# A change to a kernel

A Trainium2 kernel in Tile. Each change is traced through the code before it is run; then its result is given, and at the end why.

## The inputs

From the reference program:

~~~python
D_MODEL = 1024
BATCH = 1
SEQ = 512
DEPTH = 2
HEAD_DIM = 64
BLOCK_Q = 128
NORM_EPS = 1e-6
MLA_HEADS = 8
MLA_Q_RANK = 256
MLA_KV_RANK = 128
MLA_NOPE = 64
MLA_ROPE = 32
MLA_V = 64
ROPE_BASE = 10000.0
DIFF_HEADS = 4
DIFF_QK = 64
DIFF_V = 2 * DIFF_QK
DIL_CONFIGS = ((128, 1), (512, 4), (2048, 16))
DIL_GROUPS = len(DIL_CONFIGS)
DIL_HEADS_PER_GROUP = 4
SB_HEADS = 4
D_FF = 2816
CONV_WIDTH = 3
EVEN_SPLITS = (MLA_Q_RANK, MLA_KV_RANK, MLA_ROPE,
               DIFF_HEADS * 2 * DIFF_QK, DIFF_HEADS * 2 * DIFF_QK, DIFF_HEADS * DIFF_V)
EVEN_IN = sum(EVEN_SPLITS)
EVEN_OUT = MLA_HEADS * MLA_V + DIFF_HEADS * DIFF_V
DIL_QKV = DIL_GROUPS * DIL_HEADS_PER_GROUP * HEAD_DIM
SB_QKV = SB_HEADS * HEAD_DIM
ODD_SPLITS = (DIL_QKV, DIL_QKV, DIL_QKV, SB_QKV, SB_QKV, SB_QKV)
ODD_IN = sum(ODD_SPLITS)
ODD_OUT = DIL_HEADS_PER_GROUP * HEAD_DIM + SB_QKV
N_EVEN = (DEPTH + 1) // 2
N_ODD = DEPTH // 2
kernel_name = "hybrid_mla_diff_dilated_stickbreak_convffn"
def setup_inputs(seed: int = 0) -> dict:
    key = jax.random.key(seed)
    ks = iter(jax.random.split(key, 32))
    def nrm(shape, scale):
        return jax.random.normal(next(ks), shape, jnp.float32) * scale
    def gain(shape):
        return 1.0 + nrm(shape, 0.05)
    D = D_MODEL
    return {
        "x": nrm((BATCH, SEQ, D), 1.0),
        "ev_pre_g": gain((N_EVEN, D)),
        "ev_w_in": nrm((N_EVEN, D, EVEN_IN), D ** -0.5),
        "ev_cq_g": gain((N_EVEN, MLA_Q_RANK)),
        "ev_w_uq": nrm((N_EVEN, MLA_Q_RANK, MLA_HEADS * (MLA_NOPE + MLA_ROPE)), MLA_Q_RANK ** -0.5),
        "ev_ckv_g": gain((N_EVEN, MLA_KV_RANK)),
        "ev_w_ukv": nrm((N_EVEN, MLA_KV_RANK, MLA_HEADS * (MLA_NOPE + MLA_V)), MLA_KV_RANK ** -0.5),
        "ev_lam_q1": nrm((N_EVEN, DIFF_QK), 0.1),
        "ev_lam_k1": nrm((N_EVEN, DIFF_QK), 0.1),
        "ev_lam_q2": nrm((N_EVEN, DIFF_QK), 0.1),
        "ev_lam_k2": nrm((N_EVEN, DIFF_QK), 0.1),
        "ev_subln_g": gain((N_EVEN, DIFF_V)),
        "ev_w_out": nrm((N_EVEN, EVEN_OUT, D), EVEN_OUT ** -0.5),
        "ev_post_g": gain((N_EVEN, D)),
        "od_pre_g": gain((N_ODD, D)),
        "od_w_in": nrm((N_ODD, D, ODD_IN), D ** -0.5),
        "od_w_out": nrm((N_ODD, ODD_OUT, D), ODD_OUT ** -0.5),
        "od_post_g": gain((N_ODD, D)),
        "ffn_pre_g": gain((DEPTH, D)),
        "ffn_w_up": nrm((DEPTH, D, 2 * D_FF), D ** -0.5),
        "ffn_conv_w": nrm((DEPTH, CONV_WIDTH, 2 * D_FF), CONV_WIDTH ** -0.5),
        "ffn_conv_b": nrm((DEPTH, 2 * D_FF), 0.01),
        "ffn_w_down": nrm((DEPTH, D_FF, D), D_FF ** -0.5),
        "ffn_post_g": gain((DEPTH, D)),
    }
def setup_inputs(seed=0):
    import zlib
    import numpy as np
    out = dict(_drawn_inputs(seed))
    spreads = {}
    factors = {'ev_cq_g': 7.048,
     'ev_ckv_g': 3.572,
     'ev_lam_q2': 15.49,
     'ev_lam_k2': 56.303,
     'ffn_conv_b': 4.863,
     'ev_lam_q1': 8.0,
     'ev_lam_k1': 8.0,
     'ev_subln_g': 4.455}
    for name, (base, spread) in spreads.items():
        noise = np.random.default_rng([zlib.crc32(name.encode()), seed]).standard_normal(out[name].shape)
        drawn = base * np.exp(spread * noise) if base else spread * noise
        out[name] = __import__('jax').numpy.asarray(drawn.astype(out[name].dtype))
    for name, factor in factors.items():
        out[name] = (out[name] * factor).astype(out[name].dtype)
    return out
~~~

## The kernel

This version passes the check below. Parts that the changes do not touch are left out, as marked.

~~~python
import math
from contextlib import ExitStack
import numpy as np
import concourse.bass as bass
import concourse.tile as tile
from concourse import mybir
F32 = mybir.dt.float32
F32R = mybir.dt.float32r
BF16 = mybir.dt.bfloat16
AF = mybir.ActivationFunctionType
ALU = mybir.AluOpType
PSUM = bass.MemoryType.PSUM
SYNC = mybir.DependencyInfo(mybir.DependencyClass.Sync, mybir.DependencyReason.DATA)
P = 128
S = 512
D = 1024
NT = S // P
KD = D // P
EPS = 1e-6
BIG = 1e30
FF = 2816
NF = FF // P
HF = NF // 2
LAM_INIT = 0.8 - 0.6 * math.exp(0.0)
WARM = 16
TURN = 4
ORDER = (3, 2, 1, 0)
LATER = (0, 1, 2, 3, 4, 5, 6, 7, 10, 8, 9)
PAIRED = [f for k in range(HF) for f in (k, HF + k)]
TAIL = 4
class Weights:
    def __init__(self, nc, pool, units, depth, raw_pool=None):
        self.nc, self.pool, self.units, self.depth = nc, pool, units, depth
        self.raw_pool = raw_pool or pool
        self.raws, self.made, self.pos = [], [], 0
    def load(self):
        src, w = self.units[len(self.raws)]
        raw = self.raw_pool.tile([P, 1024], F32, tag="wraw", name="wraw", bufs=3)
        self.nc.sync.dma_start(raw[:, :w], src)
        self.raws.append(raw)
# ... lines 41 to 49 left out
        raw, self.raws[n] = self.raws[n], None
# ... lines 51 to 53 left out
    def pair(self):
        return (self.pool.tile([P, 1024], F32R, tag="wh", name="wh"),
                self.pool.tile([P, 1024], F32R, tag="wl", name="wl"))
    def split(self, h, l, raw, w):
        self.nc.scalar.copy(h[:, :w], raw[:, :w])
        self.nc.vector.tensor_tensor(l[:, :w], raw[:, :w], h[:, :w].bitcast(F32), ALU.subtract)
    def ahead(self, n):
        while len(self.made) < min(len(self.units), n):
            self._emit()
    def next(self):
        self.ahead(self.pos + self.depth)
        r = self.made[self.pos]
        self.made[self.pos] = None
        self.pos += 1
        return r
def trunk(tc, A, out):
    nc = tc.nc
    PE, ACT, DVE, POOL = nc.tensor, nc.scalar, nc.vector, nc.gpsimd
    with ExitStack() as top:
        cst = top.enter_context(tc.tile_pool(name="cst", bufs=1))
        glob = top.enter_context(tc.tile_pool(name="glob", bufs=1))
        wpool = top.enter_context(tc.tile_pool(name="wpool", bufs=5))
        chp = top.enter_context(tc.tile_pool(name="chp", bufs=2))
        gap = top.enter_context(tc.tile_pool(name="gap", bufs=1))
        GAP = 24
        def spacer(pool, w):
            POOL.memset(pool.tile([P, w], F32, tag="spacer", name="spacer", bufs=1)[:, 0:1], 0.0)
        pp = top.enter_context(tc.tile_pool(name="pp", bufs=1, space=PSUM))
        BANKS = {"a": 3, "s": 2, "t": 1, "o": 1, "n": 1}
        def bank(tag, name, *shape):
            t = pp.tile([P, S], F32, tag=tag, name=name, bufs=BANKS[tag])
            if not shape:
                return t[:]
            n = math.prod(shape)
            names = "abc"[:len(shape)]
            return t[:, :n].rearrange(f"p ({' '.join(names)}) -> p {' '.join(names)}",
                                      **dict(zip(names, shape)))
        dpool = top.enter_context(tc.tile_pool(name="dram", bufs=1, space=bass.MemoryType.DRAM))
        tc_dram = [dpool.tile([S, D], F32, tag=f"spill{n}", name=f"spill{n}") for n in range(2)]
        X = [glob.tile([P, D], F32, tag=f"X{i}", name=f"X{i}") for i in range(NT)]
        lead = cst.tile([P, 80], F32, tag="lead", name="lead")
        POOL.memset(lead[:, 0:1], 0.0)
        ident = cst.tile([P, P], F32, tag="ident", name="ident")
        epst = cst.tile([P, 4], F32, tag="epst", name="epst")
        mhalf = cst.tile([P, 4], F32, tag="mhalf", name="mhalf")
        spacer(gap, GAP)
        def load_x(i):
            nc.sync.dma_start(X[i][:], A["x"][i * P:(i + 1) * P, :])
        load_x(3)
        zero = chp.tile([P, P], F32, tag="s", name="zero")
        DVE.memset(zero[:], 0.0)
        warm = bank("o", "warm")
        for _ in range(WARM):
# ... lines 107 to 109 left out
        def ffn_units(layer):
            return ([(A["ffn_w_up"][layer, f, z], 1024) for f in range(NF) for z in range(2)]
                    + [lambda n=n: down[layer](n) for n in range(4 * HF)])
# ... lines 113 to 130 left out
        W = Weights(nc, wpool, units, 5)
        def gain(name, row):
            g = glob.tile([P, D], F32, tag="gain", name="gain", bufs=2)
            nc.sync.dma_start(g[:], A[name][row:row + 1, :].partition_broadcast(P))
            return g
        def split(h, l, src):
            ACT.copy(h, src)
            DVE.tensor_tensor(l, src, h.bitcast(F32), ALU.subtract)
        def rstd(ms, more=None):
            n = ms.shape[1]
            v = chp.tile([P, 4], F32, tag="rv", name="rv", bufs=4)
            r = chp.tile([P, 4], F32, tag="rr", name="rr", bufs=4)
            POOL.tensor_tensor(v[:, :n], ms, epst[:, :n], ALU.add)
            if more is not None:
                POOL.tensor_tensor(v[:, :n], v[:, :n], more, ALU.add)
            POOL.tensor_tensor(r[:, :n], v[:, :n], mhalf[:, :n], ALU.pow)
            return r
        def mean_square(src):
            w = src.shape[1]
            junk = chp.tile([P, D], BF16, tag="junk", name="junk", bufs=1)
            ms = chp.tile([P, 1], F32, tag="ms", name="ms", bufs=4)
            ACT.activation(junk[:, :w], src, AF.Square, scale=w ** -0.5, accum_out=ms[:])
            return rstd(ms[:])
        def new_xnT():
            return (glob.tile([P, KD, S], F32R, tag="xh", name="xh"),
                    glob.tile([P, KD, S], F32R, tag="xl", name="xl"))
        def normalise(i, g, xnT, tags, xn=None):
            r = mean_square(X[i][:])
            if xn is None:
                xn = chp.tile([P, D], F32, tag="s", name="xn")
            for c in (slice(0, S), slice(S, D)):
                DVE.scalar_tensor_tensor(xn[:, c], X[i][:, c], r[:, 0:1], g[:, c], ALU.mult, ALU.mult)
            return turned(i, xnT, tags, xn)
        def turned(i, xnT, tags, xn):
            def turn():
                for n, k0 in enumerate((0, 4)):
                    tp = bank(tags[n], "tp", 4, P)
                    for k in range(4):
                        PE.transpose(tp[:, k], xn[:, (k0 + k) * P:(k0 + k + 1) * P], ident[:])
                    d = (slice(None), slice(k0, k0 + 4), slice(i * P, (i + 1) * P))
                    split(xnT[0][d], xnT[1][d], tp)
            return turn
        def part_of(t, ms, n, a, g, between=None, dve_first=False):
# ... lines 174 to 178 left out
            def product():
                DVE.tensor_tensor(o, a, g[:, c], ALU.mult)
            if dve_first:
                product()
            junk = chp.tile([P, D], BF16, tag="junk", name="junk", bufs=1)
# ... lines 184 to 188 left out
        def begin(pool=None, tag="s"):
            return ((pool or chp).tile([P, D], F32, tag=tag, name="t", **({"bufs": 2} if tag in ("z", "sp") else {})),
                    begin_sum())
        def begin_sum():
            return chp.tile([P, 2], F32, tag="ms", name="ms2", bufs=4)
        def residual(i, parts, g, dst=None, at=None):
            t, ms = at or begin()
            last = 0 if parts[1] is None else 1
            for n in (1 - last, last):
                if parts[n] is not None:
                    part_of(t, ms, n, parts[n], g)
            r = rstd(ms[:, 1 - last:2 - last], ms[:, last:last + 1])
            if dst is None:
                DVE.scalar_tensor_tensor(X[i][:], t[:], r[:, 0:1], X[i][:], ALU.mult, ALU.add)
                return t
            store(i, t, r, dst)
        def store(i, t, r, dst):
            for q, c in ((nc.sync, slice(0, S)), (nc.scalar if i == 1 else nc.sync, slice(S, D))):
                DVE.scalar_tensor_tensor(t[:, c], t[:, c], r[:, 0:1], X[i][:, c], ALU.mult, ALU.add)
                q.dma_start(dst[i * P:(i + 1) * P, c], t[:, c])
        def mm3(o, lh, ll, rh, rl, first, last, more=False):
            PE.matmul(o, lh, rh, start=first, stop=False, skip_group_check=more)
            PE.matmul(o, lh, rl, start=False, stop=False, skip_group_check=more)
            PE.matmul(o, ll, rh, start=False, stop=last, skip_group_check=more)
# ... lines 213 to 225 left out
        def row_product(acc, terms, first, last, halves=(0, 1)):
            for half in halves:
                c = slice(half * S, half * S + S)
                for n, (lh, ll, wh, wl) in enumerate(terms):
                    mm3(acc[half], lh, ll, wh[:, c], wl[:, c], first and n == 0, last and n == len(terms) - 1)
        def down_weights(layer, sp, g_tile, t2):
            src = A["ffn_w_down"][layer]
            held = {}
            lo, hi = slice(0, S), slice(S, 2 * S)
            def sub(o, a, b):
                DVE.tensor_tensor(o, a, b, ALU.subtract)
            def add(o, a, b):
                DVE.tensor_tensor(o, a, b, ALU.add)
            def raw(pool, tag, k, c=slice(0, 2 * S)):
                r = pool.tile([P, 1024], F32, tag=tag, name="wraw", bufs=3)
                nc.sync.dma_start(r[:, :c.stop - c.start], src[k, :, c])
                return r
            def unit(n):
                if n < 2 * HF:
# ... lines 245 to 254 left out
                    else:
                        b = held.pop(k)
                        if k == 3:
                            t = glob.tile([P, KD, S], F32, tag="xh", name="t2")
# ... lines 259 to 272 left out
                else:
                    h, l = g_tile()
                    W.split(h, l, held.pop(k), S)
                return h, l
            return unit
        def ffn(layer, xnT, pending, final):
            with ExitStack() as es:
                fp = es.enter_context(tc.tile_pool(name=f"fp{layer}", bufs=1, reuse_waits="tile"))
                sp = es.enter_context(tc.tile_pool(name=f"fs{layer}", bufs=3, reuse_waits="tile"))
                cw = fp.tile([P, NF, 2, 4], F32, tag="cw", name="cw")
                nc.sync.dma_start(cw[:], A["ffn_conv"][layer])
                g_tile = lambda: (fp.tile([P, 1024], F32R, tag="gh", name="gh", bufs=HF),
                                  fp.tile([P, 1024], F32R, tag="gl", name="gl", bufs=HF))
# ... lines 286 to 289 left out
                xh, xl = xnT
                w4 = [W.next() for _ in range(4)]
                u4 = [bank(tag, "u") for tag in "ssot"]
                for half in (1, 0):
                    t = slice(half * 2 * P, (half + 1) * 2 * P)
                    for k in range(KD):
                        if half and pending and k in ((2, 6) if len(pending) > 1 else (6,)):
                            pending.pop(0)()
                        wh, wl = w4[k // 2]
                        for c in range(4):
# ... lines 300 to 303 left out
                def home(key):
                    if key not in homes:
                        pool, tag = {"X": (glob, key), "g": (glob, "gain"), "s": (chp, "s"), "x": (glob, "xl")}[key[0]]
                        if key == "xl":
                            homes[key] = pool.tile([P, KD, S], F32, tag=tag, name="hold")[:].rearrange("p a b -> p (a b)")
                            t2.update({j: homes[key][:, 1024 + j * S:1024 + (j + 1) * S] for j in range(3)})
                        else:
                            homes[key] = pool.tile([P, 1024], F32, tag=tag, name="hold", bufs=2 if key[0] in "gs" else 1)
                    return homes[key]
                whole = {3: "X3", 4: "X2", 5: "X1", 6: "X0", 10: "xl", 0: "g0", 1: "g1", 8: "s0", 9: "s1"}
                parts = {7: ("X3", "X2", "X1"), 2: ("g0", "g1", "s0")}
                def blocks(k):
                    if k in whole:
                        v = home(whole[k])[:].rearrange("p (a b) -> p a b", b=P)
                        return v[:, 1:4:2], v[:, 0:4:2], v[:, 4:6]
                    return [home(n)[:, 768:].rearrange("p (a b) -> p a b", b=P) for n in parts[k]]
                y1 = None
                for n, f in enumerate(PAIRED):
                    y = sp.tile([P, 2, S], F32, tag="y", name="y")
# ... lines 323 to 325 left out
                    for z in range(2):
                        if n < 2:
                            u = u4[2 * n + z]
                        else:
                            u = bank("as"[z], "u")
                            wh, wl = W.next()
                            for k in range(KD):
                                b = slice(k * P, (k + 1) * P)
# ... lines 334 to 363 left out
                def product(m, s, g, at, w, half, first, last, more=False, part=slice(0, S)):
                    t = slice(at * P, (at + 1) * P)
                    c = slice(half * S + part.start, half * S + part.stop)
                    mm3(bk[m, s][:, part], g[0][:, t], g[1][:, t], w[0][:, c], w[1][:, c], first, last, more)
                later = []
                def split_later():
                    k = LATER[len(later)]
                    g = g_tile()
                    if k in whole:
                        split(g[0][:, :768], g[1][:, :768], home(whole[k])[:, :768])
                    else:
                        vs = [x[:].rearrange("p (a b) -> p a b", b=P) for x in g]
                        for at, src in zip((slice(1, 4, 2), slice(0, 4, 2), slice(4, 6)), hold[k]):
                            split(vs[0][:, at], vs[1][:, at], src)
                    later.append(g)
                for k in range(HF):
                    w1, w2 = W.next(), W.next()
                    for s in range(2):
                        g = early[k]
# ... lines 383 to 390 left out
                uu = sp.tile([P, 2, S], F32, tag="y", name="uu")
# ... lines 392 to 395 left out
                PLAN = {"a": (lambda s: 3 - 2 * s, 0, 0), "b": (lambda s: 5 - s, 0, 1), "c": (lambda s: 2 - 2 * s, 1, 0)}
                def later_product(m, s, n, ws, part=slice(0, S)):
                    at, w, half = PLAN[m]
                    fresh = part.start > 0 and n == HF - TAIL
                    product(m, s, later[n], at(s), ws[w], half, fresh, n == HF - 1, not part.start, part)
                early_q = []
                for n in range(HF - TAIL):
                    ws = [W.next(), W.next()]
                    if len(later) < HF:
                        split_later()
                    for s in range(2):
# ... lines 407 to 416 left out
                    if n == 5:
                        for i in ORDER:
                            X[i] = glob.tile([P, D], F32, tag=f"X{i}", name=f"X{i}")
                            nc.sync.dma_start(X[i][:], spill[i * P:(i + 1) * P, :])
                while len(later) < HF:
                    split_later()
                ws = [[W.next(), W.next()] for _ in range(TAIL)]
                nx = None if final else new_xnT()
                turns = []
                if final:
                    with tc.manual_schedule(engines={DVE.engine, ACT.engine, POOL.engine}):
                        def bank_done(m, s, part=slice(0, S)):
                            for n in range(TAIL):
                                later_product(m, s, HF - TAIL + n, ws[n], part)
                            return bk[m, s]
                        def c_half(s, between=None):
                            part_of(*early_q[s], 0, (uu[:, s], bank_done("c", s)), g_post, between)
                            return 2 - 2 * s, early_q[s][0], rstd(early_q[s][1][:, 1:2], early_q[s][1][:, 0:1])
# ... lines 435 to 445 left out
                        v = chp.tile([P, 4], F32, tag="rv", name="rv", bufs=4)
# ... lines 447 to 458 left out
                        r = chp.tile([P, 4], F32, tag="rr", name="rr", bufs=4)
# ... lines 460 to 462 left out
                def close(i, cs, at=None):
                    turns.append(normalise(i, g_next, nx, "tn", residual(i, cs, g_post, None, at)))
                for s in range(2):
                    for m in "abc":
# ... lines 467 to 470 left out
                        if m == "c":
                            close(2 - 2 * s, ((uu[:, s], bk["c", s]), None), early_q[s])
                        if len(turns) > 1 and s == 1 and m != "c":
                            turns.pop(0)()
                return nx, turns
        def even():
            with ExitStack() as es:
                ap = es.enter_context(tc.tile_pool(name="ea", bufs=1, reuse_waits="tile"))
                dqk = [ap.tile([P, 2, S], F32, tag=f"dqk{h}", name=f"dqk{h}") for h in range(4)]
                dq, dk = [t[:, 0] for t in dqk], [t[:, 1] for t in dqk]
                dv = ap.tile([P, NT, 512], F32, tag="dv", name="dv")
                oM = (ap.tile([P, 4, S], F32R, tag="omh", name="omh"),
                      ap.tile([P, 4, S], F32R, tag="oml", name="oml"))
                g_pre = gain("ev_pre_g", 0)
                nc.sync.dma_start(ident[:], A["ident"])
                for n, i in enumerate(ORDER[1:]):
                    W.load()
                    load_x(i)
                xnT = new_xnT()
                xh, xl = xnT
                sx = es.enter_context(tc.tile_pool(name="sx", bufs=1, reuse_waits="tile"))
                def softmax_negated(ps, table, n):
                    s = sx.tile([P, S], F32, tag="s", name="s", bufs=4)
                    st = sx.tile([P, 4], F32, tag="st", name="st", bufs=6)
                    DVE.tensor_tensor_reduce(out=s[:, :n], in0=ps, in1=table, scale=1.0, scalar=3e38,
                                             op0=ALU.add, op1=ALU.min, accum_out=st[:, 0:1])
                    ACT.activation(s[:, :n], s[:, :n], AF.Exp, bias=st[:, 0:1], scale=-1.0,
                                   accum_out=st[:, 1:2])
                    return s, st
                def one_by_one(o, lh, ll, rh, rl, first, last):
                    if not first:
                        yield
                    PE.matmul(o, lh, rh, start=first, stop=False)
                    yield
                    PE.matmul(o, lh, rl, start=False, stop=False)
                    yield
                    PE.matmul(o, ll, rh, start=False, stop=last)
                def diff_qk(h, z):
                    acc = bank("a", "aqk")
                    wh, wl = W.next()
                    for k in range(KD):
                        yield from one_by_one(acc, wh[:, k * P:(k + 1) * P], wl[:, k * P:(k + 1) * P],
                                              xh[:, k], xl[:, k], k == 0, k == KD - 1)
                    if z == 0:
                        ACT.activation(dq[h], acc, AF.Copy, scale=-0.125)
                    else:
                        DVE.tensor_copy(dk[h], acc)
                def diff_v(tiles):
                    accs = [bank("a", "av") for _ in tiles]
                    for k in range(KD):
                        wh, wl = wv[k // 2]
                        c = slice((k % 2) * 512, (k % 2 + 1) * 512)
                        for a, i in zip(accs, tiles):
                            if k == 0 and i != tiles[0]:
                                yield
                            t = slice(i * P, (i + 1) * P)
                            yield from one_by_one(a, xh[:, k, t], xl[:, k, t], wh[:, c], wl[:, c], k == 0, k == KD - 1)
                    DVE.tensor_copy(dv[:, tiles[0]], accs[0])
                    ACT.copy(dv[:, tiles[1]], accs[1])
                class Fill:
                    def __init__(self, *parts):
                        self.parts = list(parts)
                    def __call__(self, n):
                        for _ in range(n):
                            if self.parts and next(self.parts[0], True):
                                self.parts.pop(0)
                    def end(self):
                        self(1000)
                everything = {PE.engine, DVE.engine, ACT.engine, POOL.engine}
                alibi, subg, neglam = [], [], []
                def tables():
                    for n in range(2):
                        alibi.append(chp.tile([P, 2, S], F32, tag="s", name="alibi"))
                        nc.scalar.dma_start(alibi[n][:], A["alibi"][:, 2 * n:2 * n + 2])
                    nc.scalar.dma_start(dv[:, 0], A["mla_mask"])
                    t = chp.tile([P, S], F32, tag="junk", name="small", bufs=1)
# ... lines 547 to 549 left out
                    v = chp.tile([P, 8], F32, tag="lam", name="lam", bufs=1)
# ... lines 551 to 560 left out
                D_UNITS = [(h, i) for h in range(4) for i in ORDER]
                def d_score(m):
                    h, i = D_UNITS[m]
                    w = (i + 1) * P
                    d_s[m] = [bank("s", "sps") for _ in range(2)]
                    for z in range(2):
                        r = slice(z * 64, (z + 1) * 64)
                        PE.matmul(d_s[m][z][:, :w], dq[h][r, i * P:(i + 1) * P], dk[h][r, :w], start=True, stop=True)
                def d_softmax(m):
                    h, i = D_UNITS[m]
                    w = (i + 1) * P
                    if i == ORDER[0]:
                        dens[h] = sx.tile([P, 6, NT], F32, tag="den", name="den", bufs=2)
                    d_s[m] = [softmax_negated(d_s[m][z][:, :w], alibi[h // 2][:, h % 2, 384 - i * P:], w)
                              for z in (0, 1)]
                def d_combine(m, between=None):
                    h, i = D_UNITS[m]
                    w = (i + 1) * P
                    (s1, st1), (s2, st2) = d_s[m]
                    v = dens[h][:, :, i:i + 1]
                    DVE.reciprocal(v[:, 0], st2[:, 1:2])
                    DVE.reciprocal(v[:, 2], st1[:, 1:2])
                    if between:
                        between()
                    DVE.scalar_tensor_tensor(v[:, 1], v[:, 0], st1[:, 1:2], neglam[0], ALU.mult, ALU.mult)
                    DVE.scalar_tensor_tensor(s1[:, :w], s2[:, :w], v[:, 1], s1[:, :w], ALU.mult, ALU.add)
                    d_s[m] = s1
                with ExitStack() as e1:
                    mp = e1.enter_context(tc.tile_pool(name="em", bufs=1, reuse_waits="tile"))
                    mq = [mp.tile([P, S], F32, tag=f"mq{h}", name=f"mq{h}") for h in range(8)]
                    mk = [mp.tile([P, S], F32, tag=f"mk{h}", name=f"mk{h}") for h in range(8)]
                    mv = mp.tile([P, NT, 512], F32, tag="mv", name="mv")
                    for n, i in enumerate(ORDER):
                        normalise(i, g_pre, xnT, "tn" if i % 2 else "ss")()
                        W.ahead((2, 3, 4, 4)[n])
                    with ExitStack() as e2:
                        cp = e2.enter_context(tc.tile_pool(name="ec", bufs=1, reuse_waits="tile"))
                        cgain = cp.tile([P, 384], F32, tag="cgain", name="cgain")
                        rtab = cp.tile([P, NT, 2, 32], F32, tag="rtab", name="rtab")
                        qtab = cp.tile([P, 2, S], F32, tag="qtab", name="qtab")
                        cT = [o[:, :3] for o in oM]
                        wc = [W.next() for _ in range(4)]
                        nc.sync.dma_start(cgain[:, :256], A["ev_cq_g"][0:1, :].partition_broadcast(P))
                        nc.sync.dma_start(cgain[:, 256:], A["ev_ckv_g"][0:1, :].partition_broadcast(P))
                        nc.sync.dma_start(rtab[:], A["rope_tok"])
                        nc.sync.dma_start(qtab[:], A["rope_q"])
                        for i in ORDER:
# ... lines 608 to 615 left out
                            ctok = cp.tile([P, 4, P], F32, tag="ctok", name="ctok", bufs=2)
                            cf = ctok[:].rearrange("p a b -> p (a b)")
                            ra = cp.tile([P, 2, 32], F32, tag="ra", name="ra", bufs=2)
# ... lines 619 to 637 left out
                        ch, cl = cT
                        uq = [W.next() for _ in range(2)]
                        kvh, kvl = W.next()
                        for p2 in range(4):
                            for z in range(2):
# ... lines 643 to 662 left out
                    sc = e1.enter_context(tc.tile_pool(name="esc", bufs=1, reuse_waits="tile"))
                    M_UNITS = [(p2, i, z) for p2 in range(4) for i in range(NT) for z in range(2)]
                    M = len(M_UNITS)
                    off = (0, 512, 896, 1152, 1280)
                    m_s, pts = {}, {}
                    def m_score(n):
                        p2, i, z = M_UNITS[n]
                        h, w = 2 * p2 + z, (i + 1) * P
                        m_s[n] = bank("s", "sps")
                        PE.matmul(m_s[n][:, :w], mq[h][:, i * P:(i + 1) * P], mk[h][:, :w], start=True, stop=True)
                    def m_softmax(n):
                        p2, i, z = M_UNITS[n]
                        w = (i + 1) * P
                        m_s[n] = softmax_negated(m_s[n][:, :w], dv[:, 0, 384 - i * P:], w)
                    def m_scale(n):
                        w = (M_UNITS[n][1] + 1) * P
                        s, st = m_s[n]
                        DVE.reciprocal(st[:, 2:3], st[:, 1:2])
                        DVE.tensor_scalar(s[:, :w], s[:, :w], st[:, 2:3], None, ALU.mult)
                    def m_turn(n):
                        p2, i, z = M_UNITS[n]
                        s, _ = m_s.pop(n)
                        if i == 0:
                            pts[p2, z] = sc.tile([P, 1280], F32, tag="pt", name="pt", bufs=3)
                        tp = bank("tn"[z], "tpp", 4, P)
                        for j in range(i + 1):
                            PE.transpose(tp[:, j], s[:, j * P:(j + 1) * P], ident[:])
                        return tp
# ... lines 691 to 704 left out
                    def m_values(p2):
                        o = bank("o", "o")
                        for j in range(NT):
                            for y in range(2):
                                h = 2 * p2 + y
                                PE.matmul(o[y * 64:(y + 1) * 64, j * P:], mv[:, j, h * 64:(h + 1) * 64],
                                          pts[p2, y][:, off[j]:off[j + 1]], start=(j == 0), stop=(j == NT - 1))
                        return o
                    W.depth = 1
                    wv = [W.next() for _ in range(4)]
                    assert len(W.made) == 13
                    made = {2: 14, 21: 15, 25: 16, 29: 17}
                    fill = Fill(diff_v((3, 2)), diff_v((1, 0)), *[diff_qk(h, z) for h in range(1, 4) for z in range(2)])
                    o = None
                    with tc.manual_schedule(engines=everything):
                        for _ in range(2):
                            W.load()
                        for n in range(M + 2):
                            m = n - M
# ... lines 724 to 740 left out
                            if n % 8 == 2 and n > 8:
                                o = m_values(n // 8 - 1)
                            fill((4, 4, 3, 3, 3, 3, 2, 2)[n % 8] if n < M else 12)
                            if n + 1 >= M:
                                d_score(m + 1)
                            if n % 8 == 3 and n > 8:
                                split(oM[0][:, n // 8 - 1], oM[1][:, n // 8 - 1], o)
                            if n in made:
                                W.ahead(made[n])
                                W.load()
                        o = m_values(3)
                sc = es.enter_context(tc.tile_pool(name="esd", bufs=1, reuse_waits="tile"))
                spacer(sc, 32)
                oD = (sc.tile([P, 4, S], F32R, tag="odh", name="odh"),
                      sc.tile([P, 4, S], F32R, tag="odl", name="odl"))
                g_post, g_next = gain("ev_post_g", 0), gain("ffn_pre_g", 0)
                wx = es.enter_context(tc.tile_pool(name="ewx", bufs=2, reuse_waits="tile"))
                spacer(wx, 64)
                W2 = Weights(nc, wx, [(A["ev_w_out"][k], 1024) for k in range(3)], 3, wpool)
                W2.depth = 1
                make = W2.pair
                def pair():
                    if len(W2.made) < 2:
                        return make()
                    return [ap.tile([P, D], F32R, tag=f"dqk{n}", name="wo") for n in range(2)]
                W2.pair = pair
                def d_turn(m):
                    h, i = D_UNITS[m]
                    s = d_s.pop(m)
                    tp = bank("t", "tpp", 4, P)
                    for j in range(i + 1):
                        PE.transpose(tp[:, j], s[:, j * P:(j + 1) * P], ident[:])
                    return tp
                def d_copy(m, tp):
                    i = D_UNITS[m][1]
                    pt = sc.tile([P, 4, P], F32, tag="pt", name="pt", bufs=3)
                    (ACT.copy if i % 2 else DVE.tensor_copy)(pt[:, :i + 1], tp[:, :i + 1])
                    d_pt[m] = pt
                def d_value(m):
                    h, i = D_UNITS[m]
                    if i == ORDER[0]:
                        otoks[h] = sc.tile([P, NT, P], F32, tag="otok", name="otok2", bufs=2)
                    pt = d_pt.pop(m)
                    o = bank("o", "o", P)
                    for j in range(i + 1):
                        PE.matmul(o[:], pt[:, j], dv[:, j, h * P:(h + 1) * P], start=(j == 0), stop=(j == i))
                    return o
                def d_out(m, o):
                    h, i = D_UNITS[m]
                    v, otok = dens[h][:, :, i:i + 1], otoks[h]
                    DVE.tensor_scalar(otok[:, i], o[:], v[:, 2], None, ALU.mult)
                    jk = sc.tile([P, P], BF16, tag="jk", name="jk")
                    ACT.activation(jk[:], otok[:, i], AF.Square, scale=P ** -0.5, accum_out=v[:, 3])
                    d_r[m] = rstd(v[:, 3])
                def d_norm(m):
                    h, i = D_UNITS[m]
                    o = otoks[h][:, i]
                    DVE.scalar_tensor_tensor(o, o, d_r.pop(m)[:, 0:1], subg[0], ALU.mult, ALU.mult)
                def d_finish(h):
                    tp = bank("n" if h < 2 else "t", "tpo", NT, P)
                    for i in range(NT):
                        PE.transpose(tp[:, i], otoks[h][:, i], ident[:])
                    split(oD[0][:, h], oD[1][:, h], tp.rearrange("p a b -> p (a b)"))
                def normed(i, r, t):
                    for c in (slice(0, S), slice(S, D)):
                        DVE.scalar_tensor_tensor(t[:, c], X[i][:, c], r[:, 0:1], g_next[:, c], ALU.mult, ALU.mult)
                BANK = {3: "aa", 2: "an", 1: "ss", 0: "aa"}
                accs, wout = {}, {}
                def project(i, half, part):
                    q = slice(i * P, (i + 1) * P)
                    c = slice(half * S, half * S + S)
                    if i not in accs:
                        accs[i] = [bank(tag, "ao") for tag in BANK[i]]
                    o = (oM, oD)[part]
                    for k in range(4):
                        if 4 * part + k not in wout:
                            wout[4 * part + k] = W.next()
                        wh, wl = wout[4 * part + k]
                        a = (accs[i][half], o[0][:, k, q], o[1][:, k, q], wh[:, c], wl[:, c])
                        if part:
                            mm3(*a, False, k == 3)
                        else:
                            yield from one_by_one(*a, k == 0, False)
                N = len(D_UNITS)
                early = [(i, half) for i in (3, 2, 1) for half in range(2)]
                fill.parts += [project(*e, 0) for e in early]
                made = {3: (W, 18), 5: (W, 19), 6: (W2, 1), 7: (W, 20), 8: (W2, 2), 9: (W, 21), 10: (W2, 3),
                        11: (W, 22), 13: (W, 23), 15: (W, 24)}
                quota = [0, 0, 15, 18] + [12] * 8 + [9] * 6 + [5] * 2
                norms, turns = [], []
                with tc.manual_schedule(engines=everything):
                    W.ahead(17)
                    split(oM[0][:, 3], oM[1][:, 3], o)
                    for m in range(2, N + 4):
# ... lines 835 to 846 left out
                        n = quota[m]
                        fill(n - n // 2)
                        if m + 1 < N:
                            d_score(m + 1)
                        fill(n // 2)
                        if 0 <= m - 4 < N:
                            d_norm(m - 4)
                            if m == N + 3:
                                fill.end()
                            if (m - 4) % 4 == 3:
                                d_finish((m - 4) // 4)
                        if m in made:
                            w, k = made[m]
                            w.ahead(k)
                            if w is W2:
                                wout[k - 1] = w.next()
                    for n, i in enumerate(ORDER):
                        t, ms = begin() if n < 2 else (ap.tile([P, D], F32, tag=f"dqk{n}", name="t"), begin_sum())
                        for half in range(2):
# ... lines 866 to 868 left out
                            if half == 0:
                                part_of(t, ms, 0, accs[i][0], g_post, dve_first=True)
                                if n > 1:
                                    turns.pop(0)()
                                if n:
                                    j, tj = norms.pop()
                                    rj = mean_square(X[j][:])
                        part_of(t, ms, 1, accs[i][1], g_post)
# ... lines 877 to 886 left out
                def turn_next():
                    turns[0]()
                    normed(i, r, t)
                return nx, [turn_next, turns[1]]
        def odd(xnT, pending):
            xh, xl = xnT
            with ExitStack() as es:
                ap = es.enter_context(tc.tile_pool(name="oa", bufs=1, reuse_waits="tile"))
                cq = [ap.tile([P, S], F32, tag=f"cq{u}", name=f"cq{u}") for u in range(6)]
                ck = [ap.tile([P, S], F32, tag=f"ck{u}", name=f"ck{u}") for u in range(6)]
                cv = ap.tile([P, NT, 256], F32, tag="cv", name="cv")
                cv12 = ap.tile([P, 4, 512], F32, tag="cv12", name="cv12")
                tab12 = ap.tile([P, 2, 4, P], F32, tag="tab12", name="tab12")
                nc.scalar.dma_start(tab12[:], A["dil_tab12"])
                oS = (ap.tile([P, 2, S], F32R, tag="osh", name="osh"),
                      ap.tile([P, 2, S], F32R, tag="osl", name="osl"))
                ob = ap.tile([P, 4, 4, 66], F32, tag="ob", name="ob")
                on = ap.tile([P, NT, 4, 66], F32, tag="on", name="on")
                sb = es.enter_context(tc.tile_pool(name="sb", bufs=1, reuse_waits="tile"))
                sq, sk = [[t[:, u] for u in range(2)] for t in (sb.tile([P, 2, S], F32, tag="sq", name="sq"),
                                                                sb.tile([P, 2, S], F32, tag="sk", name="sk"))]
                sv = sb.tile([P, NT, 256], F32, tag="sv", name="sv")
                smask = sb.tile([P, S], F32, tag="smask", name="smask")
                tri = sb.tile([P, 2, P], F32R, tag="tri", name="tri")
                trif = sb.tile([P, 2, P], F32, tag="z", name="trif", bufs=2)
# ... lines 912 to 914 left out
                def proj_T(dst, scale, permuted, on_act):
                    acc = bank("a", "apt")
                    wh, wl = W.next()
                    for k in range(KD):
                        mm3(acc[:], wh[:, k * P:(k + 1) * P], wl[:, k * P:(k + 1) * P],
# ... lines 920 to 928 left out
                def proj_V(dst):
                    ws = [W.next() for _ in range(2)]
                    def tile_V(i):
                        t = slice(i * P, (i + 1) * P)
                        a = bank("a", "apv")
                        for k in range(KD):
                            wh, wl = ws[k // 4]
                            c = slice((k % 4) * 256, (k % 4 + 1) * 256)
                            mm3(a[:, :256], xh[:, k, t], xl[:, k, t], wh[:, c], wl[:, c], k == 0, k == KD - 1)
                        if i % 2:
                            DVE.tensor_copy(dst[:, i], a[:, :256])
                        else:
                            ACT.copy(dst[:, i], a[:, :256])
                    return tile_V
                ws = [W.next() for _ in range(4)]
                for i in ORDER:
                    t = slice(i * P, (i + 1) * P)
                    a = bank("a", "av12")
                    for k in range(KD):
                        if k == KD // 2 and pending:
                            pending.pop(0)()
                        wh, wl = ws[k // 2]
                        c = slice((k % 2) * 512, (k % 2 + 1) * 512)
                        mm3(a[:], xh[:, k, t], xl[:, k, t], wh[:, c], wl[:, c], k == 0, k == KD - 1)
                    st = sb.tile([P, 512], F32, tag="sp", name="vst", bufs=2)
# ... lines 954 to 964 left out
                def sb_scores(u):
                    zs = [sb.tile([P, 1280], F32, tag="z", name="z", bufs=2) for _ in range(2)]
# ... lines 967 to 978 left out
                    for z in zs:
                        sp = sb.tile([P, 1280], F32, tag="sp", name="sp", bufs=2)
                        DVE.tensor_scalar(sp[:], z[:], 40.0, None, ALU.min)
                        ACT.activation(sp[:], sp[:], AF.Exp)
                        sps.append(sp)
                    return list(zip(zs, sps))
                def sb_softplus(z, sp):
                    ACT.activation(sp[:], sp[:], AF.Ln, bias=1.0)
                    DVE.tensor_tensor(sp[:], z[:], sp[:], ALU.max)
                def sb_weights(z, sp):
                    sh = sb.tile([P, 1280], F32R, tag="sh", name="sh")
                    sl = sb.tile([P, 1280], F32R, tag="sl", name="sl")
# ... lines 991 to 1003 left out
                def sb_values(u, a, o):
                    for j in range(NT):
                        for n in range(2):
                            h = 2 * u + n
                            PE.matmul(o[n * 64:(n + 1) * 64, j * P:], sv[:, j, h * 64:(h + 1) * 64],
                                      a[n][:, off[j]:off[j + 1]], start=(j == 0), stop=(j == NT - 1))
                T12 = [lambda t=t, x=x: proj_T(t[x], (-0.125, 1.0)[t is ck], True, t is cq)
                       for x in range(2, 6) for t in (cq, ck)]
                for u in range(2):
                    zs = sb_scores(u)
                    for _ in range(2):
                        T12.pop(0)()
                    for v in zs:
                        sb_softplus(*v)
                    T12.pop(0)()
                    for v in zs:
                        sb_weights(*v)
                    T12.pop(0)()
                    o = bank("o", "osb")
                    sb_values(u, [z for z, _ in zs], o)
                    split(oS[0][:, u], oS[1][:, u], o)
                o12 = {}
                def score12(hp, rp):
                    def f(_):
                        zp = [bank("s", "z12", 2, 2, P) for _ in range(2)]
                        s = sb.tile([P, 2, 2, 2, P], F32, tag="z", name="s12", bufs=2)
                        nm = sb.tile([P, 2, 2], F32, tag="nm12", name="nm12", bufs=2)
# ... lines 1031 to 1051 left out
                def turn12(hp, rp):
                    def f(s):
                        pt = sb.tile([P, 2, 2, 2, P], F32, tag="sp", name="pt12", bufs=2)
                        for y in range(2):
                            tp = bank("tn"[y], "t12", 2, 2, P)
                            for rr in range(2):
                                for g in range(2):
                                    PE.transpose(tp[:, rr, g], s[:, y, rr, g], ident[:])
                            if y:
                                ACT.copy(pt[:, y], tp)
                            else:
                                DVE.tensor_copy(pt[:, y], tp)
                        return pt
# ... lines 1065 to 1087 left out
                oG = [[ap.tile([P, S], F32R, tag=f"cq{2 + 2 * n + k}", name="og") for k in range(2)] for n in range(2)]
                st0 = ap.tile([P, 2, NT, 4], F32, tag="st0", name="st0")
                wt = ap.tile([P, 2, NT, 4], F32, tag="wt", name="wt")
                tab0 = sb.tile([P, 4, 256], F32, tag="sh", name="tab0")
                nc.sync.dma_start(tab0[:], A["dil_tab0"])
                span0 = {i: (max(0, i - 1), (i + 1 - max(0, i - 1)) * P) for i in range(NT)}
                def score0(i):
                    def f(_):
                        j0, w = span0[i]
                        z = [bank("s", "z0", 2, 256) for _ in range(2)]
                        s = sb.tile([P, 4, 256], F32, tag="z", name="s0", bufs=2)
# ... lines 1099 to 1114 left out
                def turn0(i):
                    def f(s):
                        w = span0[i][1]
                        pt = sb.tile([P, 4, 256], F32, tag="sp", name="pt0", bufs=2)
# ... lines 1119 to 1124 left out
                        mn = sb.tile([P, 4], F32, tag="mn", name="mn", bufs=2)
                        dn = sb.tile([P, 2, 4], F32, tag="dn", name="dn", bufs=2)
# ... lines 1127 to 1138 left out
                def value0(i):
                    def f(pt):
# ... lines 1141 to 1147 left out
                        m = [ap.tile([P, 4, 64], F32, tag=f"ck{2 + 2 * n + i % 2}", name=f"m{n}") for n in range(2)]
# ... lines 1149 to 1154 left out
                def merged(i):
                    def f(m):
                        tp = bank("t", "tpo", 2, P)
                        for k in range(2):
                            PE.transpose(tp[:, k], m[:, k * P:(k + 1) * P], ident[:])
                        q = slice(i * P, (i + 1) * P)
                        for k in range(2):
                            split(oG[0][k][:, q], oG[1][k][:, q], tp[:, k])
                    return f
                W2 = Weights(nc, None, [(A["od_w_out"][k], 1024) for k in range(2)], 2, wpool)
                homes = [[(sb, "sq"), (sb, "sk")], [(sb, "sv"), (ap, "tab12")]]
                W2.pair = lambda: [pool.tile([P, D], F32R, tag=tag, name="wo") for pool, tag in homes.pop(0)]
                wo2 = [W2.next() for _ in range(2)]
                tile_V = proj_V(cv)
                skewed([[g(i) for g in (score0, turn0, value0, merged)] for i in ORDER],
                       [lambda i=i: tile_V(i) for i in ORDER])
                g_post, g_next = gain("od_post_g", 0), gain("ffn_pre_g", 1)
                wout = wo2 + [W.next() for _ in range(2)]
                nx = new_xnT()
                def normed(i, r, t):
                    for c in (slice(0, S), slice(S, D)):
                        DVE.scalar_tensor_tensor(t[:, c], X[i][:, c], r[:, 0:1], g_next[:, c], ALU.mult, ALU.mult)
                norms, turns = [], []
                with tc.manual_schedule(engines={PE.engine, DVE.engine, ACT.engine, POOL.engine}):
                    for n, i in enumerate(ORDER):
                        q = slice(i * P, (i + 1) * P)
                        acc = [bank("as"[i % 2], "ao") for _ in range(2)]
                        terms = [(oS[0][:, k, q], oS[1][:, k, q], *wout[2 + k]) for k in range(2)]
                        terms += [(oG[0][k][:, q], oG[1][k][:, q], *wout[k]) for k in range(2)]
                        t, ms = begin(sb, ("z", "sp")[n % 2])
                        row_product(acc, terms, True, True, (0,))
                        part_of(t, ms, 0, acc[0], g_post, dve_first=True)
                        if n > 1:
                            turns.pop(0)()
                        if n:
                            j, tj = norms.pop()
                            rj = mean_square(X[j][:])
                        row_product(acc, terms, True, True, (1,))
# ... lines 1193 to 1200 left out
                def turn_next():
                    turns[0]()
                    normed(i, r, t)
# ... lines 1204 to 1215 left out
    def cols(w, n):
        k, c = w.shape
        return w.reshape(k // P, P, c // n, n).transpose(2, 1, 0, 3).reshape(c // n, P, (k // P) * n)
    def rows(w, n):
        k, c = w.shape
        return w.reshape(k // P // n, n, P, c).transpose(0, 2, 1, 3).reshape(k // P // n, P, n * c)
# ... lines 1222 to 1262 left out
    to = np.concatenate([c2.T, s2.T, one], 0) * sc
# ... lines 1264 to 1281 left out
def kernel(**inputs):
    import concourse.bacc as bacc
    from concourse.bass_utils import run_bass_kernel_spmd
    arrays = layout(inputs)
    nc = bacc.Bacc("TRN2", target_bir_lowering=False, num_devices=1, dynamic_dma_scratch_size=1024)
    A = {n: nc.dram_tensor(f"in_{n}", v.shape, mybir.dt.from_np(v.dtype), kind="ExternalInput").ap()
         for n, v in arrays.items()}
    out = nc.dram_tensor("out_0_dram", (S, D), F32, kind="ExternalOutput").ap()
    with tile.TileContext(nc) as tc:
        trunk(tc, A, out)
    r = run_bass_kernel_spmd(nc, [{f"in_{n}": v for n, v in arrays.items()}], core_ids=[0])
    return r.results[0]["out_0_dram"].reshape(1, S, D)
~~~

## The check

Each version is built for the chip and then run in the instruction-level simulator with its race detector on. The run must end, and the outputs must be finite and agree with the reference within bounds. A version can fail by a data race, a semaphore race, a deadlock, NaN or inf, wrong values, a read of memory that it has not written, or a refusal by the build. The simulator fills memory that was never written with NaN and refuses most reads of bytes that still belong to an earlier tile. Tile gives a tile its slot at its first write; tiles of one tag take their slots in the order in which the code first writes them, while other ready work may be reordered; a deadlock over slots is found when the kernel is built.

## Change 1, to the kernel above

~~~diff
--- before.py
+++ after.py
@@ -713,13 +713,14 @@
                     W.depth = 1
                     wv = [W.next() for _ in range(4)]
                     assert len(W.made) == 13
-                    made = {2: 14, 21: 15, 25: 16, 29: 17}
+                    made = {10: 14, 26: 16, 30: 17}
                     fill = Fill(diff_v((3, 2)), diff_v((1, 0)), *[diff_qk(h, z) for h in range(1, 4) for z in range(2)])
                     o = None
                     with tc.manual_schedule(engines=everything):
-                        for _ in range(2):
-                            W.load()
                         for n in range(M + 2):
+                            if n + 6 in made:
+                                while len(W.raws) < made[n + 6]:
+                                    W.load()
                             m = n - M
                             if n == 0:
                                 m_score(0)
@@ -747,7 +748,6 @@
                                 split(oM[0][:, n // 8 - 1], oM[1][:, n // 8 - 1], o)
                             if n in made:
                                 W.ahead(made[n])
-                                W.load()
                         o = m_values(3)
                 sc = es.enter_context(tc.tile_pool(name="esd", bufs=1, reuse_waits="tile"))
                 spacer(sc, 32)
@@ -824,12 +824,13 @@
                 N = len(D_UNITS)
                 early = [(i, half) for i in (3, 2, 1) for half in range(2)]
                 fill.parts += [project(*e, 0) for e in early]
-                made = {3: (W, 18), 5: (W, 19), 6: (W2, 1), 7: (W, 20), 8: (W2, 2), 9: (W, 21), 10: (W2, 3),
-                        11: (W, 22), 13: (W, 23), 15: (W, 24)}
-                quota = [0, 0, 15, 18] + [12] * 8 + [9] * 6 + [5] * 2
+                made = dict(zip((2, 3, 6, 7, 10, 11, 14, 15, 17, 18), (W, W, W2, W2, W2, W, W, W, W, W)))
+                loads = list(made.values())
+                quota = [15, 18, 12, 12, 12, 11, 11, 11, 11, 11] + [10] * 4 + [8] * 4
                 norms, turns = [], []
                 with tc.manual_schedule(engines=everything):
-                    W.ahead(17)
+                    for _ in range(2):
+                        loads.pop(0).load()
                     split(oM[0][:, 3], oM[1][:, 3], o)
                     for m in range(2, N + 4):
                         if m - 2 < N:
@@ -844,11 +845,11 @@
                             d_out(m - 3, o)
                         if m - 1 < N:
                             d_combine(m - 1)
-                        n = quota[m]
-                        fill(n - n // 2)
+                        n = quota[m - 2]
+                        fill((n + 2) // 2 if m == 11 else (n + 1) // 2)
                         if m + 1 < N:
                             d_score(m + 1)
-                        fill(n // 2)
+                        fill((n - 1) // 2 if m == 11 else n // 2)
                         if 0 <= m - 4 < N:
                             d_norm(m - 4)
                             if m == N + 3:
@@ -856,10 +857,12 @@
                             if (m - 4) % 4 == 3:
                                 d_finish((m - 4) // 4)
                         if m in made:
-                            w, k = made[m]
-                            w.ahead(k)
+                            w = made[m]
+                            w.ahead(len(w.made) + 1)
                             if w is W2:
-                                wout[k - 1] = w.next()
+                                wout[len(w.made) - 1] = w.next()
+                            if loads:
+                                loads.pop(0).load()
                     for n, i in enumerate(ORDER):
                         t, ms = begin() if n < 2 else (ap.tile([P, D], F32, tag=f"dqk{n}", name="t"), begin_sum())
                         for half in range(2):
~~~

### Trace

**Step 1. The diff in order.**
- Hunk 1: the phase-one `made` goes from `{2: 14, 21: 15, 25: 16, 29: 17}` to `{10: 14, 26: 16, 30: 17}`. The two loads before the loop go, and a `while len(W.raws) < made[n + 6]` load comes in. It touches tags `wraw`, `wh`, `wl`.
- Hunk 2: the `W.load()` after `W.ahead(made[n])` goes.
- Hunk 3: the phase-two `made` maps m to an object, `loads` lists ten loads, `quota` is shortened and re-based, and `W.ahead(17)` becomes two loads.
- Hunk 4: `quota[m - 2]`, and a special split of the two fills at m == 11.
- Hunk 5: `w.ahead(len(w.made) + 1)`, `wout[len(w.made) - 1]`, and one load per entry.

**Step 2. How far the fill has run when phase one ends.** `Fill.__call__` makes one `next` per count. In `diff_v` there are 8 k times 2 tiles times 3 matmuls = 48 matmuls with 47 yields between them, so one part takes 48 counts and two take 96. The loop gives `(4, 4, 3, 3, 3, 3, 2, 2)` = 24 per 8 trips, which is 96 over n = 0..31. Trips 32 and 33 give 12 each, 24 in all. `diff_qk` has 8 times 3 = 24 matmuls, and its last `next` also emits the copy. Phase one thus ends with `diff_qk(1, 0)` complete, on the printed lines. Lines 724 to 740 are left out.

**Step 3. Pairs in phase one.** Does an early `ahead` overwrite `wv`? Made is 13 by the assert, and `wv` is the last four, units 9 to 12. The tag has 5 slots. Unit 13 (n=10) takes the slot of unit 8. Unit 14 takes that of unit 9, last read at count 48 + 12 = 60, and unit 15 that of unit 10, last read at 72. At the end of trip 23 the count is 72, so n=26 comes after both. Unit 16 (n=30) takes that of unit 11, last read at 84, and trip 27 ends at 86. The PE reads are traced ahead of the writes, so no cycle forms. `diff_qk(1, 0)` calls `W.next()` at n=32 and unit 13 exists.

**Step 4. Raw buffers in phase one.** `_emit` is partly left out. If raws equal made at 13, n=4 loads unit 13, n=20 loads 14 and 15, and n=24 loads 16. Held at n=24: 14, 15, 16, three against `bufs=3`. Trip 26 consumes 14 and 15, trip 30 consumes 16. If raws were already ahead, the `while` loads less. Nothing overfills on the printed lines.

**Step 5. Phase-two loads.** Before the loop W loads 17 and 18. m=2 emits 17 and loads W2 unit 0; m=3 emits 18 and loads W2 unit 1. m=6, 7, 10 emit W2 units 0, 1, 2 and load W2 unit 2, W 19, W 20. m=11, 14, 15 emit 19, 20, 21 and load 21, 22, 23. m=17, 18 emit 22, 23 with `loads` empty. The end is 24 made, the same as the old `(W, 24)`. Two raws are in flight at rest. `wout[len(w.made) - 1]` yields 0, 1, 2 as W2.next returns units 0, 1, 2.

**Step 6. Phase-two pair slots.** Unit 17 takes the slot of 12 (`wv[3]`, last read at count 96), 18 that of 13 (`diff_qk(1, 0)`, done). Units 19 to 23 take those of 14 to 18, whose `diff_qk` readers come before m=12. The third W2 pair goes to `dqk0` and `dqk1` at m=10; their last reader is `d_score(7)`, traced at m=6. These close.

**Step 7. Does each `diff_qk` finish before the `d_score` that reads it?** Five parts remain: (1,1), (2,0), (2,1), (3,0), (3,1), ending at phase-two counts 24, 48, 72, 96, 120. `d_score(m + 1)` sits between the two fills and moves to a new head at m = 3, 7, 11.
- m=3: 15 + (18+1)//2 = 15 + 9 = 24. Needed 24: met exactly, as in the old version (15 + 9).
- m=7: 15+18+12+12+12 = 69, plus (11+1)//2 = 6 gives 75. Needed 72.
- m=11: m=7..10 add 11 each, so 69 + 44 = 113. The first fill is `(n + 2) // 2` with n = `quota[9]` = 11, so 13//2 = 6. The sum is 119. Needed 120.

**Step 8. Rechecking the count at m=11.** `quota` indices 0..9 are 15, 18, 12, 12, 12, 11, 11, 11, 11, 11, and m=11 uses index 9. The special branch gives 6 and then (11-1)//2 = 5, the same as the ordinary (11+1)//2 = 6 and 11//2 = 5, so it moves nothing for an odd quota. The old version had 15+18+7·12 = 117 plus 6 = 123, above 120. The new one is one short, unless an unseen line gives an additional fill count.

**Step 9. What the missing count does.** The 120th `next` of `diff_qk(3, 1)` issues `PE.matmul(o, ll, rh, ...)` of the last k and then `DVE.tensor_copy(dk[h], acc)` with h = 3. `d_score(12)` (h = 3, i = 3) at m=11 reads `dk[3][r, :512]` in both z matmuls. `dk[3]` is `dqk3[:, 1]`, whose only writer is that copy; `dq[3]` (`dqk3[:, 0]`) was written at count 96. The copy is traced after the read, so Tile sees a write that must follow the read, not a read that must wait. The manual schedule fixes PE in this order. Pool `ea` is opened new in `even()` beneath live outer pools, and no printed line writes that half earlier. The matmul reads never-written bytes.

**Step 10. The remaining fill.** The sum is 196 against the 192 needed (120 + 6·12). `project` reaches k=3 at count 130, in m=12, after unit 19 was made at m=11. `project(1, ·)` takes the `s` banks at count 169, in m=16, after `d_score(15)` at m=14. `project(2, 1)` writes bank `n` from 157, in m=15, after `d_finish(1)` at m=11. All hold.

**Step 11. Forecast.** Loads, pairs and banks close. The one fault is that the fill reaches 119 of 120 counts before `d_score(12)`, so K of difference head 3 is read before its only writer is traced. It is certain on every schedule if the printed fills are all there are. The first thing met is a read of unwritten memory. The remaining doubt is an unseen fill count in the omitted loop lines.

Verdict before the run: it reads memory that it has not written, or goes out of bounds (chance of passing: 22 in 100).

### Result

The version read memory that it had not written, or went out of bounds.

~~~text
RuntimeError: Attempt to read data for sbuf tensor dqk3_116 (id: 19) accessed memory that's uninitialized
~~~

## Trying a fix

Steps 8 and 9 found it: `dqk3_116` is the tile behind `dq[3]` and `dk[3]`, and `d_score(12)` reads its unwritten half after 119 counts of 120. One count moved across that score at m == 11 suffices and leaves `quota` alone.

~~~diff
--- before.py
+++ after.py
@@ -847,8 +847,8 @@
                             d_combine(m - 1)
                         n = quota[m - 2]
-                        fill((n + 2) // 2 if m == 11 else (n + 1) // 2)
+                        fill((n + 3) // 2 if m == 11 else (n + 1) // 2)
                         if m + 1 < N:
                             d_score(m + 1)
-                        fill((n - 1) // 2 if m == 11 else n // 2)
+                        fill((n - 2) // 2 if m == 11 else n // 2)
                         if 0 <= m - 4 < N:
                             d_norm(m - 4)
~~~

With n = 11 the fills become 7 and 4. The first reaches 113 + 7 = 120, so the copy into `dk[3]` is traced before `d_score(12)`. The trip still ends at 124, which leaves the later projections, weights and banks where they were. The scores at m = 3 and m = 7 already have 24 and 75 counts. What remains is a fault in the left-out lines, which the early stop could have hidden. Chance of passing: 87 in 100.

The patched version passed the check.

The run confirms the cure: with 7 and 4 the first fill reaches exactly 120 before `d_score(12)`. The patched version was not run on a chip. It writes no wait by hand, lets Tile make `d_score(12)` wait for the copy, leaves the trip's total at 11 and gives up no part of the change. The printed arithmetic shows no further place to mend, though m = 3 is equally tight at 24 of 24. The feared fault in the left-out lines did not show.

## Why change 1 failed

A read traced before its buffer's only write has no earlier writer to wait for. This follows from the code and the first run, in which the simulator refused the unwritten bytes. Before the change, the old quota's 123 counts at that point protected the read, three more than needed.

The emitted order alone would feed stale SBUF bytes to the scores, so a chip would be harmed too.

The trace in hindsight. Step 7 decided it, and step 8 showed that the special case moves nothing for a quota of 11. Step 9 miscounts in its wording: the 120th count of phase two is the 24th `next` of `diff_qk(3, 1)`, not its 120th, which leaves its conclusion as it is. Steps 2 and 4 leaned on left-out lines (724 to 740, and `_emit`). The first run, and the pass of the patched version after one count was moved, settle the doubt about an unseen fill count. That pass agrees with the closings on loads, pairs and banks in the simulator; those on a chip are not run.

To carry over. When a change re-budgets how many generator steps run per trip, add up the cumulative count at each trip where a consumer moves to a new buffer, and compare it with the count at which that buffer's last producer step, the final copy included, is issued.
